# A change to a kernel

A Trainium2 kernel in Tile. Each change is traced through the code before it is run; then its result is given, and at the end why.

## The inputs

From the reference program:

~~~python
D_MODEL = 1024
BATCH = 1
SEQ = 256
DEPTH = 2
HEAD_DIM = 64
ROT_DIM = HEAD_DIM // 4
ROPE_THETA = 500000.0
DIL_GROUPS = ((128, 1), (512, 4), (2048, 16))
HEADS_PER_DIL_GROUP = 2
N_HEADS_A = len(DIL_GROUPS) * HEADS_PER_DIL_GROUP
N_HEADS_B = 6
N_HEADS_M = 4
MOBA_BLOCK = 256
MOBA_TOPK = 3
MOBA_Q_CHUNK = 32
N_MEM = 256
D_FF = 4 * D_MODEL
N_BRANCH = 3
WIDTH_A = N_HEADS_A * HEAD_DIM
WIDTH_A_OUT = HEADS_PER_DIL_GROUP * HEAD_DIM
WIDTH_B = N_HEADS_B * HEAD_DIM
WIDTH_M = N_HEADS_M * HEAD_DIM
D_IN = 3 * WIDTH_A + 3 * WIDTH_B + WIDTH_M + N_BRANCH * D_MODEL
RMS_EPS = 1e-6
NEG_INF = -1e30
kernel_name = 'hybrid_dilated_moba_memory_block'
_drawn_inputs = setup_inputs
def setup_inputs(seed: int = 0) -> dict:
    key = jax.random.key(seed)
    ks = jax.random.split(key, 16)
    def nrm(k, shape, fan_in):
        return jax.random.normal(k, shape, jnp.float32) * (fan_in ** -0.5)
    def gain(k, shape):
        return 1.0 + 0.05 * jax.random.normal(k, shape, jnp.float32)
    return {
        'x': jax.random.normal(ks[0], (BATCH, SEQ, D_MODEL), jnp.float32),
        'mem': jax.random.normal(ks[1], (BATCH, N_MEM, D_MODEL), jnp.float32),
        'norm_mix': gain(ks[2], (DEPTH, D_MODEL)),
        'w_in': nrm(ks[3], (DEPTH, D_MODEL, D_IN), D_MODEL),
        'w_proj_a': nrm(ks[4], (DEPTH, WIDTH_A_OUT, D_MODEL), WIDTH_A_OUT),
        'w_proj_b': nrm(ks[5], (DEPTH, WIDTH_B, D_MODEL), WIDTH_B),
        'w_proj_m': nrm(ks[6], (DEPTH, WIDTH_M, D_MODEL), WIDTH_M),
        'w_out': nrm(ks[7], (DEPTH, D_MODEL, D_MODEL), D_MODEL),
        'norm_mem': gain(ks[8], (DEPTH, D_MODEL)),
        'w_mem_kv': nrm(ks[9], (DEPTH, D_MODEL, 2 * WIDTH_M), D_MODEL),
        'norm_mlp': gain(ks[10], (DEPTH, D_MODEL)),
        'w_up': nrm(ks[11], (DEPTH, D_MODEL, D_FF), D_MODEL),
        'w_down': nrm(ks[12], (DEPTH, D_FF, D_MODEL), D_FF),
        'norm_final': gain(ks[13], (D_MODEL,)),
    }
def setup_inputs(seed=0):
    import zlib
    import numpy as np
    out = dict(_drawn_inputs(seed))
    spreads = {}
    factors = {'norm_mix': 2.978, 'norm_mem': 8.0}
    for name, (base, spread) in spreads.items():
        noise = np.random.default_rng([zlib.crc32(name.encode()), seed]).standard_normal(out[name].shape)
        drawn = base * np.exp(spread * noise) if base else spread * noise
        out[name] = jnp.asarray(drawn.astype(out[name].dtype))
    for name, factor in factors.items():
        out[name] = (out[name] * factor).astype(out[name].dtype)
    return out
~~~

## The kernel

This version passes the check below. Parts that the changes do not touch are left out, as marked.

~~~python
from collections import deque
from contextlib import ExitStack
import numpy as np
import concourse.bass as bass
import concourse.tile as tile
from concourse import mybir
from concourse.masks import make_identity
from concourse._compat import with_exitstack
F32 = mybir.dt.float32
F32R = mybir.dt.float32r
BF16 = mybir.dt.bfloat16
AF = mybir.ActivationFunctionType
# ... lines 13 to 15 left out
P = 128
D = 1024
S = 256
KT = D // P
DEPTH = 2
HD = 64
NMEM = 256
# ... lines 23 to 25 left out
WA, WB, WM = 384, 384, 256
OB = 3 * WA
OM = OB + 3 * WB
OG = OM + WM
SHUF = list(range(8, 16)) + list(range(0, 8)) + list(range(16, 32))
QK_SCALE = HD ** -0.5
LOOK = 3
@with_exitstack
def hybrid_kernel(ctx, tc, x, xT, mem, memT, gains, g_final, rope, masks, w_in, w_pa, w_pb, w_pm,
                  w_out, w_mkv, w_up, w_down, out):
    nc = tc.nc
    pool = ctx.enter_context(tc.tile_pool(name="sb", bufs=1))
    psp = ctx.enter_context(tc.tile_pool(name="ps", bufs=1, space=PSUM))
# ... lines 39 to 41 left out
    def ps():
        b = free_banks.popleft()
        t = psp.tile([P, 512], F32, tag=f"b{b}", name=f"ps_b{b}", bufs=1)
        bank_of[id(t)] = (b, t)
        return t
    def pf(t):
        free_banks.append(bank_of.pop(id(t))[0])
    def sb(shape, dt, tag, bufs):
        return pool.tile(shape, dt, tag=tag, name=tag, bufs=bufs)
    f32 = lambda ap: ap.bitcast(F32)
# ... lines 52 to 59 stand in the diff
    xT3 = xT.rearrange("(k p) t -> p k t", p=P)
    xs = sb([P, 2, D], F32, "x", 1)
    rp = sb([P, 2, S], F32, "rope", 1)
    mask = sb([P, 4, 384], BF16, "mask", 1)
    units = []
    groups = []
    raws, split = {}, {}
    state = {"dma": 0, "split": 0, "slot": 0}
    def unit(srcs, kk, n, subs, emits):
        u = len(units)
        units.append((srcs, kk, n))
        k0 = 0
        for c, e in zip(subs, emits):
            groups.append({"u": u, "k0": k0, "c": c, "n": n, "emit": e,
                           "pe": [], "pre": [], "post": []})
            k0 += c
        assert k0 == kk and kk * n <= 2048
    def dma_to(u):
        while state["dma"] <= min(u, len(units) - 1):
            srcs, kk, n = units[state["dma"]]
            t = sb([P, 2048], F32, "raw", 3)
            v = t[:, :kk * n].rearrange("p (k n) -> p k n", k=kk)
            k0 = 0
            for ap, c in srcs:
                nc.sync.dma_start(v[:, k0:k0 + c, :], ap)
                k0 += c
            raws[state["dma"]] = v
            state["dma"] += 1
# ... lines 88 to 102 left out
    def defer(d, fn):
        groups[state["slot"] + d]["post"].append(fn)
# ... lines 105 to 110 left out
    def split_gain(hi, lo, src, g):
        nc.scalar.activation(hi, src, AF.Copy, scale=g)
        nc.vector.scalar_tensor_tensor(lo, src, g, f32(hi), op0=ALU.mult, op1=ALU.subtract)
# ... lines 114 to 116 left out
    L = [dict() for _ in range(DEPTH)]
    def mean_square(ss, n):
        ms = sb([P, 2], F32, "ms", 2)
        if n == 2:
            tot = sb([P, 2], F32, "sstot", 2)
            nc.vector.tensor_tensor(tot, ss[:, :, 0], ss[:, :, 1], op=ALU.add)
        else:
            tot = ss
        nc.vector.tensor_scalar(ms, tot, 1.0 / D, EPS, op0=ALU.mult, op1=ALU.add)
        return ms
    def rstd_of(ms, name, bufs=2):
        r = sb([P, 2], F32, name, bufs)
        nc.gpsimd.tensor_tensor(r, ms, neghalf, op=ALU.pow)
        return r
    def bcast_rows(r):
        p = ps()
        for t in range(2):
            nc.tensor.transpose(p[:, t * P:(t + 1) * P], r[:, t:t + 1].to_broadcast([P, P]), ident)
        return p
    def row_tables(l, r):
# ... lines 137 to 175 stand in the diff
        nc.vector.stream_shuffle(sh, p[:, :S], SHUF)
        nc.gpsimd.tensor_tensor(sh, sh, sinr, op=ALU.mult)
        nc.gpsimd.tensor_tensor(c, c, sh, op=ALU.add)
        return c
    def scaled_evac(p, rbc):
        c = sb([P, S], F32, "rc", 6)
        nc.vector.tensor_tensor(c, rbc, p, op=ALU.mult)
        return c
    def qk_unit(l, col, kind, key0, rope_it, act, wsrc, ntile, rows_key):
        st = {}
        def emit(first, last, ks):
            def f(hi, lo):
                tiles = act()
                if first:
                    st["p"] = [ps() for _ in range(ntile)]
                for i in range(ntile):
                    for c, k in enumerate(ks):
                        ah, al = tiles[k // 4]
                        mm3(st["p"][i][:, :S], hi[:, c, i * P:(i + 1) * P],
                            lo[:, c, i * P:(i + 1) * P], ah[:, k % 4, :], al[:, k % 4, :],
# ... lines 196 to 202 stand in the diff
                                f_ = scaled_evac(st["p"][i][:, :S], rows_key())
                            pf(st["p"][i])
                            fn = split_q if kind == "q" else split_k
                            defer(1 + i, lambda fn=fn, i=i, f_=f_: fn(l, (key0, i), f_))
                    return ev
            return f
        n = ntile * P
        if ntile == 3:
            def half(h, cut=(2, 2)):
                k0 = 4 * h
                ks = [k0 + sum(cut[:i]) for i in range(len(cut))]
                unit([(wsrc[:, k0:k0 + 4, col:col + n], 4)], 4, n, cut,
                     [emit(k == 0, k + c == KT, list(range(k, k + c))) for k, c in zip(ks, cut)])
            return half
        unit([(wsrc[:, :, col:col + n], 8)], 8, n, [4, 4],
             [emit(True, False, [0, 1, 2, 3]), emit(False, True, [4, 5, 6, 7])])
    def v_unit(l, col, n, act, wsrc, key, rows):
        st = {}
        nh = n // HD
        def emit(first, last, ks):
            def f(hi, lo):
# ... lines 224 to 232 left out
                if last:
                    def ev():
                        r = rows()
                        for t in range(2):
                            v = sb([P, nh, 2, HD], F32R, "V" + key[0], 2)
                            src = st["p"][t][:, :n].rearrange("p (h d) -> p h d", h=nh)
                            nc.scalar.activation(v[:, :nh, 0, :], src, AF.Copy, scale=r[:, t:t + 1])
                            nc.vector.scalar_tensor_tensor(
                                v[:, :nh, 1, :], src, r[:, t:t + 1], f32(v[:, :nh, 0, :]),
                                op0=ALU.mult, op1=ALU.subtract)
                            L[l]["V", key, t] = v
                            pf(st["p"][t])
                    return ev
            return f
        if n == 384:
            for h in range(2):
                k0 = 4 * h
                unit([(wsrc[:, k0:k0 + 4, col:col + n], 4)], 4, n, [2, 2],
                     [emit(h == 0, False, [k0, k0 + 1]), emit(False, h == 1, [k0 + 2, k0 + 3])])
        else:
            unit([(wsrc[:, :, col:col + n], 8)], 8, n, [4, 4],
                 [emit(True, False, [0, 1, 2, 3]), emit(False, True, [4, 5, 6, 7])])
    HEADS = ([("a", g, j) for j in range(2) for g in range(3)] + [("m", m // 2, m % 2) for m in range(4)]
             + [("b", b // 2, b % 2) for b in range(6)])
    def h_scores(l, i):
        br, pr, j = HEADS[i]
        q = L[l]["q", (br, pr)]
        ka, kb = L[l]["k", (br, pr)]
# ... lines 261 to 270 stand in the diff
        if br == "m":
            mx = sb([P, 2], F32, "mx", 3)
            nc.vector.reduce_max(mx, p.rearrange("p (t k) -> p t k", t=2), axis=AX.X)
            L[l]["sm", i] = p
        else:
            if br == "b" or pr == 0:
                L[l]["mxt"] = sb([P, 2, 3], F32, "mxt", 3)
            mt = L[l]["mxt"]
            g = pr if br == "a" else 0
            typ = pr if br == "a" else 3
            sm = sb([P, 512], F32, "P", 5)
            for t, (o, n) in enumerate(((0, P), (P, S))):
                nc.vector.tensor_tensor_reduce(sm[:, o:o + n], p[:, o:o + n], mask[:, typ, o:o + n],
                                               1.0, -3.0e38, ALU.add, ALU.max, mt[:, t, g:g + 1])
            L[l]["sm", i] = sm
            pf(p)
            mx = None
            if br == "b":
                mx = mt[:, :, 0]
            elif pr == 2:
                mx = sb([P, 2], F32, "mx", 3)
# ... lines 292 to 315 stand in the diff
        if br == "a":
            tot = sb([P, 2], F32, "dtot", 3)
            nc.vector.reduce_sum(tot, den, axis=AX.X)
        else:
            tot = den[:, :, 0]
        rd = sb([P, 2], F32, "rd", 3)
        nc.vector.reciprocal(rd, tot)
        for ii in [i - 2, i - 1, i] if br == "a" else [i]:
            L[l]["rd", ii] = rd
    def h_norm(l, i):
        br, pr, j = HEADS[i]
        p, rd = L[l]["P", i], L[l]["rd", i]
        n0 = S if br == "m" else P
        for t, (o, n) in enumerate(((0, n0), (n0, S))):
            nc.vector.tensor_scalar(p[:, o:o + n], p[:, o:o + n], rd[:, t:t + 1], None, op0=ALU.mult)
    def h_transpose(l, i):
        br, pr, j = HEADS[i]
# ... lines 333 to 335 left out
        for src, dst in blocks:
            nc.tensor.transpose(t[:, dst:dst + P], p[:, src:src + P], ident)
        L[l]["T", i] = t
    def h_tevac(l, i):
        br, pr, j = HEADS[i]
        n = 512 if br == "m" else 384
        hi = sb([P, 512], F32R, "pth", 2)
        lo = sb([P, 512], F32R, "ptl", 2)
# ... lines 344 to 346 left out
    def h_pv(l, i):
        br, pr, j = HEADS[i]
        hi, lo = L[l]["PT", i]
# ... lines 350 to 353 left out
        first, last = br != "a" or pr == 0, br != "a" or pr == 2
        for kt in range(2):
            v = L[l]["V", br, kt][:, h, :, :].rearrange("p a d -> p (a d)")
            if br == "m" or kt == 0:
                oc, c = slice(0, S), slice(kt * S, kt * S + S)
            else:
                oc, c = slice(P, S), slice(S, S + P)
            nc.tensor.matmul(o[:, oc], lhsT=v, rhs=hi[:, c], start=first and kt == 0, stop=False)
            nc.tensor.matmul(o[:, oc], lhsT=v, rhs=lo[:, c], start=False, stop=last and kt == 1)
        L[l]["O", i] = o
    def h_out(l, i):
        br, pr, j = HEADS[i]
        o = L[l]["O", i]
        key = ("oT", br, 0 if br == "a" else pr)
        if j == 0:
# ... lines 369 to 375 stand in the diff
        if j == 1:
            def f():
                hi = sb([P, S], F32R, "oh", 6)
                lo = sb([P, S], F32R, "ol", 6)
                split_plain(hi, lo, of)
# ... lines 381 to 392 stand in the diff
        qa = qk_unit(l, 0, "q", "a", True, hT, win, 3, None)
        ka = qk_unit(l, WA, "k", "a", True, hT, win, 3, None)
        if l == 0:
            qa(0, (1, 1, 2))
        else:
            qa(0)
        ka(0)
# ... lines 400 to 418 stand in the diff
                b = {}
                def emit(first, last, ks, br=br, n=n, b=b):
# ... lines 421 to 428 stand in the diff
                                ah, al = st["hT"][k // 4]
                                mm3(b["p"][t], ah[:, k % 4, tt], al[:, k % 4, tt], hi[:, c, :],
                                    lo[:, c, :], k == 0, k == KT - 1)
                        if last:
                            fn = AF.Copy if b["raw"] else AF.Sigmoid
# ... lines 434 to 475 stand in the diff
            rs = lambda w: w.rearrange("(k p) n -> p k n", p=P)[:, :, nn]
            b = {}
            def gemm(pt, key, t, hi, lo, c, start, stop):
# ... lines 479 to 524 stand in the diff
                    for c in range(4):
                        nc.tensor.transpose(p[:, c * P:(c + 1) * P],
                                            st["y", n][t][:, c * P:(c + 1) * P], ident)
                    if t == 0:
                        st["yT", n] = (sb([P, 4, S], F32R, "ahi", 2), sb([P, 4, S], F32R, "alo", 2))
                    hi, lo = st["yT", n]
                    tt = slice(t * P, (t + 1) * P)
# ... lines 532 to 539 stand in the diff
            for n in range(2):
                def emit(first, last, ks, half=half, n=n):
                    def f(hi, lo):
                        if first and half == 0:
                            for t in range(2):
                                acc[t, n] = ps()
                        for t in range(2):
                            tt = slice(t * P, (t + 1) * P)
                            for c, k in enumerate(ks):
                                ah, al = st["yT", k // 4]
                                mm3(acc[t, n], ah[:, k % 4, tt], al[:, k % 4, tt], hi[:, c, :],
# ... lines 551 to 557 stand in the diff
                                    residual(l, "mlp", acc, 0, 0, None)
                                    residual(l, "mlp", acc, 1, 0, None)
# ... lines 560 to 565 stand in the diff
                unit([(wo3[:, k0:k0 + 4, n * 512:(n + 1) * 512], 4)], 4, 512, [2, 2],
# ... lines 567 to 572 stand in the diff
        dacc = {}
# ... lines 574 to 581 stand in the diff
            else:
                nc.scalar.activation(tt.rearrange("p a t -> p (a t)"), p[0], AF.Relu)
            for t in p:
                pf(t)
            nc.scalar.activation(uh, tt, AF.Square)
            nc.vector.tensor_tensor(sq, tt, tt, op=ALU.mult)
            nc.vector.tensor_sub(ul, sq, f32(uh))
            us[c] = (uh, ul)
        def up_first():
            b = {}
            def emit(ks):
                def f(hi, lo):
                    if ks[0] == 0:
                        b["p"] = [ps() for _ in range(4)]
                    for i in range(4):
                        for cc, k in enumerate(ks):
                            ah, al = st["mlpT"][k // 4]
                            mm3(b["p"][i][:, :S], hi[:, cc, i * P:(i + 1) * P],
                                lo[:, cc, i * P:(i + 1) * P], ah[:, k % 4, :], al[:, k % 4, :],
                                k == 0, k == KT - 1)
                    if ks[-1] == KT - 1:
                        def ev():
                            for c in range(2):
                                up_evac(c, b["p"][2 * c:2 * c + 2])
                        return ev
                return f
# ... lines 608 to 613 left out
            def emit(last):
                def f(hi, lo):
                    if not last:
                        b["w"] = (hi, lo)
                        return None
                    p = ps()
                    for i in range(2):
                        for (wh, wl), k0 in ((b["w"], 0), ((hi, lo), 4)):
                            ah, al = st["mlpT"][k0 // 4]
                            for cc in range(4):
                                mm3(p[:, i * S:(i + 1) * S], wh[:, cc, i * P:(i + 1) * P],
                                    wl[:, cc, i * P:(i + 1) * P], ah[:, cc, :], al[:, cc, :],
                                    k0 + cc == 0, k0 + cc == KT - 1)
                    return lambda: up_evac(c, [p])
                return f
            unit([(wu[:, :, c * 256:(c + 1) * 256], 8)], 8, 256, [4, 4], [emit(False), emit(True)])
        def down_unit(c, n):
            whole = c == 7 and n == 1 and l == DEPTH - 1
            b = {}
            def mms(t, ks, hi, lo):
                tt = slice(t * P, (t + 1) * P)
                for cc, k in enumerate(ks):
                    uh, ul = us[2 * c + k // 2]
                    mm3(dacc[t, n], uh[:, k % 2, tt], ul[:, k % 2, tt], hi[:, cc, :],
                        lo[:, cc, :], c == 0 and k == 0, c == 7 and k == 3)
            def emit(ks, first, last):
                def f(hi, lo):
                    if c == 0 and first:
                        for t in range(2):
                            dacc[t, n] = ps()
                    if whole and first:
                        b["w"] = (ks, hi, lo)
                        return None
                    fin = last and c == 7
                    for t in range(2):
                        if whole:
                            mms(t, *b["w"])
# ... lines 651 to 659 stand in the diff
                            if n == 0:
                                residual(l, "next", dacc, 0, 0, st["r2"])
                                residual(l, "next", dacc, 1, 0, st["r2"])
                                if l + 1 == DEPTH:
                                    start_out()
                            else:
                                residual(l, "next", dacc, 1, 1, st["r2"])
                                if l + 1 < DEPTH:
# ... lines 668 to 673 stand in the diff
            unit([(wsrc, 4)], 4, 512, [2, 2], [emit([0, 1], True, False), emit([2, 3], False, True)])
        up_first()
        up_unit(2)
        for c in range(8):
            down_unit(c, 0)
# ... lines 679 to 686 stand in the diff
        if r2 is None:
            nc.vector.tensor_tensor(xx, xx, acc[t, n], op=ALU.add)
        else:
            nc.vector.scalar_tensor_tensor(xx, acc[t, n], r2[:, t:t + 1], xx, op0=ALU.mult,
                                           op1=ALU.add)
        pf(acc[t, n])
        key = (l, what)
        if key not in rs_state:
            rs_state[key] = sb([P, 2, 2], F32, "ss", 2)
        square_sum(xx, rs_state[key][:, t, n:n + 1])
    def feat_half(l, what, n):
        dst = "mlpT" if what == "mlp" else "hT"
        ll = l if what == "mlp" else l + 1
# ... lines 700 to 702 left out
        hi = sb([P, 4, S], F32R, "ahi", 2)
        lo = sb([P, 4, S], F32R, "alo", 2)
# ... lines 705 to 731 left out
    def start_out():
        ss = rs_state[DEPTH - 1, "next"]
# ... lines 734 to 736 left out
            o = sb([P, 512], F32, "P", 5)
            nc.vector.tensor_tensor(o, xs[:, t, :512], gfin[0][:, :512], op=ALU.mult)
            fin[t] = (m0, o)
    def finish_out(t):
        ss = rs_state[DEPTH - 1, "next"]
# ... lines 742 to 744 left out
        o1 = sb([P, 512], F32, "P", 5)
        nc.vector.tensor_tensor(o1, xs[:, t, 512:], gfin[0][:, 512:], op=ALU.mult)
        nc.vector.scalar_tensor_tensor(ms, ss[:, t, 1:2], 1.0 / D, m0, op0=ALU.mult, op1=ALU.add)
        nc.gpsimd.tensor_tensor(r, ms, neghalf[:, 0:1], op=ALU.pow)
        nc.vector.tensor_scalar(o1, o1, r, None, op0=ALU.mult)
        nc.sync.dma_start(out[t * P:(t + 1) * P, 512:], o1)
        nc.scalar.activation(o0, o0, AF.Copy, scale=r)
        nc.scalar.dma_start(out[t * P:(t + 1) * P, :512], o0)
    mem_state = {}
    def mem_rows_load():
        mem_state["m"] = sb([P, 2, D], F32, "raw", 3)
        nc.sync.dma_start(mem_state["m"], mem.rearrange("(t p) d -> p t d", p=P))
    def mem_stats():
        ss = sb([P, 2], F32, "ss0", 2)
        m = mem_state["m"]
        for t in range(2):
            square_sum(m[:, t, :], ss[:, t:t + 1])
        mem_state["rstd"] = rstd_of(mean_square(ss, 1), "mrstd", 1)
    def mem_rows():
        p = bcast_rows(mem_state["rstd"])
        rbc = sb([P, S], F32, "mrbc", 1)
        nc.scalar.activation(rbc, p[:, :S], AF.Copy)
# ... lines 767 to 810 stand in the diff
    split_to(1)
    first_operand(2)
    first_operand(3)
    split_to(LOOK - 1)
    def first_stats():
        ss = sb([P, 2], F32, "ss0", 2)
        for t in range(2):
            square_sum(xs[:, t, :], ss[:, t:t + 1])
# ... lines 819 to 838 stand in the diff
        for f in g["pe"]:
            f()
        if "mid" in g:
            g["mid"]()
# ... lines 843 to 848 stand in the diff
        for f in g["post"]:
            f()
        if ev is not None:
            ev()
def _rope_tables():
    f = np.float32
    half = 8
    inv = (f(1.0) / (f(500000.0) ** (np.arange(0, 2 * half, 2, dtype=f) / f(2 * half)))).astype(f)
# ... lines 857 to 870 left out
    for win, dil in ((128, 1), (512, 4), (2048, 16)):
# ... lines 872 to 886 left out
    gains = np.concatenate([np.asarray(inputs[n]) for n in ("norm_mix", "norm_mem", "norm_mlp")], 0)
    gains = c(gains.reshape(3 * DEPTH, KT, P).transpose(2, 0, 1))
# ... lines 889 to 904 left out
~~~

## The check

Each version is built for the chip and then run in the instruction-level simulator with its race detector on. The run must end, and the outputs must be finite and agree with the reference within bounds. A version can fail by a data race, a semaphore race, a deadlock, NaN or inf, wrong values, a read of memory that it has not written, or a refusal by the build. The simulator fills memory that was never written with NaN and refuses most reads of bytes that still belong to an earlier tile. Tile gives a tile its slot at its first write; tiles of one tag take their slots in the order in which the code first writes them, while other ready work may be reordered; a deadlock over slots is found when the kernel is built.

## Change 1, to the kernel above

~~~diff
--- before.py
+++ after.py
@@ -52,8 +52,6 @@
     ident = sb([P, P], F32, "ident", 1)
     neghalf = sb([P, 2], F32, "neghalf", 1)
     nc.gpsimd.memset(neghalf, -0.5)
-    warm = sb([P, 2], F32, "warm", 1)
-    nc.scalar.activation(warm, neghalf, AF.Exp)
     make_identity(nc, ident)
     gain = sb([P, 3 * DEPTH, KT], F32, "gain", 1)
     xT_raw = [sb([P, 2, S], F32, "P", 5) for _ in range(KT // 2)]
@@ -137,39 +135,37 @@
         p = bcast_rows(r)
         cosr = sb([P, S], F32, "cosr", 1)
         sinr = sb([P, S], F32, "sinr", 1)
-        rbc = sb([P, S], F32, "rbc", 1)
         nc.vector.tensor_tensor(cosr, rp[:, 0, :], p[:, :S], op=ALU.mult)
         nc.vector.tensor_tensor(sinr, rp[:, 1, :], p[:, :S], op=ALU.mult)
-        nc.scalar.activation(rbc, p[:, :S], AF.Copy)
         pf(p)
-        L[l]["tables"] = (cosr, sinr, rbc)
+        L[l]["tables"] = (cosr, sinr)
+        rq = sb([P, 2], F32, "rq", 2)
+        nc.vector.tensor_scalar(rq, r, QK_SCALE, None, op0=ALU.mult)
+        L[l]["rq"] = rq
     def square_sum(src, acc):
         w = 1
         for d in src.shape[1:]:
             w *= d
         junk = sb([P, 1024], BF16, "P", 5)
         nc.scalar.activation(junk[:, :w], src, AF.Square, accum_out=acc)
-    def pair_tiles(l, key):
-        return [sb([P, 2, S], F32R, "qk", 12) for _ in range(3)] if key[0] == "k" else None
     def split_q(l, key, qf):
-        q = sb([P, 2, S], F32R, "qk", 12)
+        q = sb([P, 2, S], F32R, "qk", 11)
         L[l]["q", key] = q
         for j in range(2):
             a, b = slice(64 * j, 64 * j + 64), slice(64 - 64 * j, 128 - 64 * j)
             nc.scalar.activation(q[a, j, :], qf[a, :], AF.Copy)
             nc.vector.tensor_sub(q[b, j, :], qf[a, :], f32(q[a, j, :]))
     def split_k(l, key, kf):
-        ka = sb([P, 2, S], F32R, "qk", 12)
-        kb = sb([P, 2, S], F32R, "qk", 12)
+        ka = sb([P, 2, S], F32R, "qk", 11)
+        kb = sb([P, S], F32R, "kb", 5)
         L[l]["k", key] = (ka, kb)
         for j in range(2):
             a, b = slice(64 * j, 64 * j + 64), slice(64 - 64 * j, 128 - 64 * j)
             nc.scalar.activation(ka[a, j, :], kf[a, :], AF.Copy)
             nc.scalar.activation(ka[b, j, :], kf[a, :], AF.Copy)
-            nc.vector.tensor_sub(kb[a, j, :], kf[a, :], f32(ka[a, j, :]))
-            nc.vector.tensor_sub(kb[b, j, :], kf[a, :], f32(ka[a, j, :]))
+            nc.vector.tensor_sub(kb[a, :], kf[a, :], f32(ka[a, j, :]))
     def rope_evac(l, p):
-        cosr, sinr, _ = L[l]["tables"]
+        cosr, sinr = L[l]["tables"]
         c = sb([P, S], F32, "rc", 6)
         sh = sb([P, S], F32, "rs", 3)
         nc.vector.tensor_tensor(c, cosr, p[:, :S], op=ALU.mult)
@@ -196,7 +192,14 @@
                             k == 0, k == KT - 1)
                 if last:
                     def ev():
+                        if "tables" not in L[l] and l == 0 and rope_it:
+                            defer(1, ev)
+                            return
                         for i in range(ntile):
+                            if key0 == "m" and kind == "q":
+                                split_q(l, (key0, i), st["p"][i][:, :S])
+                                pf(st["p"][i])
+                                continue
                             if rope_it:
                                 f_ = rope_evac(l, st["p"][i])
                             else:
@@ -261,10 +264,11 @@
         p = ps()
         L[l]["S", i] = p
         n0 = S if br == "m" else P
+        a = slice(64 * j, 64 * j + 64)
         for t, (o, n) in enumerate(((0, n0), (n0, S))):
             qt = q[:, j, t * P:(t + 1) * P]
             nc.tensor.matmul(p[:, o:o + n], lhsT=qt, rhs=ka[:, j, :n], start=True, stop=False)
-            nc.tensor.matmul(p[:, o:o + n], lhsT=qt, rhs=kb[:, j, :n], start=False, stop=True)
+            nc.tensor.matmul(p[:, o:o + n], lhsT=qt[a, :], rhs=kb[a, :n], start=False, stop=True)
     def h_max(l, i):
         br, pr, j = HEADS[i]
         p = L[l]["S", i]
@@ -292,24 +296,28 @@
                 nc.vector.reduce_max(mx, mt, axis=AX.X)
         if mx is not None:
             nm = sb([P, 2], F32, "nm", 3)
-            nc.vector.tensor_scalar(nm, mx, -QK_SCALE, None, op0=ALU.mult)
+            if br == "m":
+                nc.vector.scalar_tensor_tensor(nm, mx, -1.0, L[l]["rq"], op0=ALU.mult, op1=ALU.mult)
+            else:
+                nc.vector.tensor_scalar(nm, mx, -QK_SCALE, None, op0=ALU.mult)
             L[l]["nm", i] = nm
-    def h_softmax(l, i):
+    def h_exp(l, i, last):
         br, pr, j = HEADS[i]
-        nm = L[l]["nm", i]
-        idx = [i - 2, i - 1, i] if br == "a" else [i]
-        den = sb([P, 2, 3], F32, "den", 3)
+        nm = L[l]["nm", last]
+        if br != "a" or pr == 0:
+            L[l]["den", last] = sb([P, 2, 3], F32, "den", 3)
+        g = pr if br == "a" else 0
+        den = L[l]["den", last]
         n0 = S if br == "m" else P
-        for g, ii in enumerate(idx):
-            src = L[l]["sm", ii]
-            dst = sb([P, 512], F32, "P", 5) if br == "m" else src
-            for t, (o, n) in enumerate(((0, n0), (n0, S))):
-                nc.scalar.activation(dst[:, o:o + n], src[:, o:o + n], AF.Exp, bias=nm[:, t:t + 1],
-                                     scale=QK_SCALE, accum_out=den[:, t, g:g + 1])
-            L[l]["P", ii] = dst
-            if br == "m":
-                pf(src)
-        L[l]["den", i] = den
+        src = L[l]["sm", i]
+        dst = sb([P, 512], F32, "P", 5) if br == "m" else src
+        for t, (o, n) in enumerate(((0, n0), (n0, S))):
+            nc.scalar.activation(dst[:, o:o + n], src[:, o:o + n], AF.Exp, bias=nm[:, t:t + 1],
+                                 scale=L[l]["rq"][:, t:t + 1] if br == "m" else QK_SCALE,
+                                 accum_out=den[:, t, g:g + 1])
+        L[l]["P", i] = dst
+        if br == "m":
+            pf(src)
     def h_den(l, i):
         br, pr, j = HEADS[i]
         den = L[l]["den", i]
@@ -369,7 +377,7 @@
             L[l][key + ("f",)] = sb([P, S], F32, "of", 2)
         of = L[l][key + ("f",)]
         a, b = slice(64 * j, 64 * j + 64), slice(64 - 64 * j, 128 - 64 * j)
-        tmp = sb([P, S], F32, "ot", 2)
+        tmp = sb([P, S], F32, "ot", 1)
         nc.scalar.activation(tmp[a, :], o[b, :S], AF.Copy)
         nc.vector.tensor_tensor(of[a, :], tmp[a, :], o[a, :S], op=ALU.add)
         pf(o)
@@ -381,12 +389,18 @@
                 L[l][key] = (hi, lo)
             defer(1, f)
     ACT_H = [None, None]
+    def mem_units(l, kv):
+        wkv = w_mkv[l].rearrange("(k p) n -> p k n", p=P)
+        mT = lambda: L[l]["mT"]
+        if kv == "k":
+            L[l]["g_mem"] = len(groups)
+            qk_unit(l, 0, "k", "m", False, mT, wkv, 2, lambda: mem_state["rbc"])
+        else:
+            v_unit(l, WM, WM, mT, wkv, "m", lambda: mem_state["rstd"])
     def layer(l):
         st = L[l]
         win = w_in[l].rearrange("(k p) n -> p k n", p=P)
-        wkv = w_mkv[l].rearrange("(k p) n -> p k n", p=P)
         hT = lambda: st["hT"]
-        mT = lambda: st["mT"]
         rows = lambda: st["rstd"]
         g0 = len(groups)
         st["g0"] = g0
@@ -400,19 +414,32 @@
         st["g_h1"] = len(groups)
         qa(1)
         ka(1)
-        base = len(groups) + 2
+        at = {}
         v_unit(l, 2 * WA, WA, hT, win, "a", rows)
-        st["g_mem"] = len(groups)
-        qk_unit(l, 0, "k", "m", False, mT, wkv, 2, lambda: mem_state["rbc"])
-        v_unit(l, WM, WM, mT, wkv, "m", lambda: mem_state["rstd"])
-        qk_unit(l, OM, "q", "m", False, hT, win, 2, lambda: st["tables"][2])
-        for col, kind in ((OB, "q"), (OB + WB, "k")):
+        at["va"] = len(groups)
+        gate_units = []
+        def b_units(col, kind):
             u = qk_unit(l, col, kind, "b", True, hT, win, 3, None)
             u(0)
             u(1)
-        v_unit(l, OB + 2 * WB, WB, hT, win, "b", rows)
-        last_exp = base + 34
+            at[kind + "b"] = len(groups)
+        def rest_units():
+            gate_units[0]()
+            qk_unit(l, OM, "q", "m", False, hT, win, 2, None)
+            b_units(OB, "q")
+            if l == 0:
+                mem_units(l, "k")
+                mem_units(l, "v")
+            gate_units[1]()
+            b_units(OB + WB, "k")
+            gate_units[2]()
+            v_unit(l, OB + 2 * WB, WB, hT, win, "b", rows)
+            at["vb"] = len(groups)
+            for u in gate_units[3:]:
+                u()
+            at["end"] = len(groups)
         raw_blocks = []
+        n_raw = 4
         for n in range(2):
             for br in range(3):
                 col = OG + br * D + n * 512
@@ -421,8 +448,6 @@
                     def f(hi, lo):
                         if first:
                             b["p"] = [ps() for _ in range(2)]
-                            if "gate" not in st:
-                                st["gate"] = sb([P, 3, 2, D], F32, "gate", 1)
                         for t in range(2):
                             tt = slice(t * P, (t + 1) * P)
                             for c, k in enumerate(ks):
@@ -434,42 +459,33 @@
                             def ev():
                                 for t in range(2):
                                     nc.scalar.activation(
-                                        st["gate"][:, br, t, n * 512:(n + 1) * 512], b["p"][t], fn,
+                                        gate(br, t, n), b["p"][t], fn,
                                         scale=st["rstd"][:, t:t + 1])
                                     pf(b["p"][t])
                             return ev
                     return f
-                for h in range(2):
-                    k0 = 4 * h
-                    unit([(win[:, k0:k0 + 4, col:col + 512], 4)], 4, 512, [2, 2],
-                         [emit(h == 0, False, [k0, k0 + 1]), emit(False, h == 1, [k0 + 2, k0 + 3])])
-                b["raw"] = len(groups) - 1 <= last_exp
+                def block(emit=emit, col=col):
+                    for h in range(2):
+                        k0 = 4 * h
+                        unit([(win[:, k0:k0 + 4, col:col + 512], 4)], 4, 512, [2, 2],
+                             [emit(h == 0, False, [k0, k0 + 1]), emit(False, h == 1, [k0 + 2, k0 + 3])])
+                b["raw"] = len(gate_units) < n_raw
                 if b["raw"]:
                     raw_blocks.append((br, n))
-        def late_sigmoid():
-            for br, n in raw_blocks:
-                for t in range(2):
-                    g = st["gate"][:, br, t, n * 512:(n + 1) * 512]
-                    nc.scalar.activation(g, g, AF.Sigmoid)
-        groups[last_exp + 1]["post"].append(late_sigmoid)
-        T0 = [base + 6 + 2 * i for i in range(16)]
-        S0 = [base, base + 1, base + 2, base + 6, base + 7, base + 9] + [t - 5 for t in T0[6:]]
-        add = lambda g, w, fn, i: groups[g][w].append(lambda: fn(l, i))
-        for i in range(16):
-            add(S0[i], "pe", h_scores, i)
-            add(S0[i], "post", h_max, i)
-            if i in (2, 5) or i >= 6:
-                add(S0[i] + 1, "post", h_softmax, i)
-                add(S0[i] + 2, "post", h_den, i)
-        for i in range(16):
-            add(T0[i] - 1, "post", h_norm, i)
-        for i in range(16):
-            add(T0[i], "pe", h_transpose, i)
-            add(T0[i], "post", h_tevac, i)
-            add(T0[i] + 3, "pe", h_pv, i)
-            if i in (2, 5) or i >= 6:
-                add(T0[i] + 3, "post", h_out, i)
-        assert T0[15] + 4 < len(groups)
+                gate_units.append(block)
+        rest_units()
+        def gate(br, t, n):
+            if br == 0:
+                if "gate0" not in st:
+                    st["gate0"] = sb([P, 2, D], F32, "gate0", 1)
+                return st["gate0"][:, t, n * 512:(n + 1) * 512]
+            if "gate12" not in st:
+                st["gate12"] = sb([P, 2, 2, D], F32, "gate12", 1)
+            return st["gate12"][:, br - 1, t, n * 512:(n + 1) * 512]
+        def late_sigmoid(br, n):
+            for t in range(2):
+                g = gate(br, t, n)
+                nc.scalar.activation(g, g, AF.Sigmoid)
         wa, wb, wm, wo = w_pa[l], w_pb[l], w_pm[l], w_out[l]
         for n in range(2):
             nn = slice(n * 512, (n + 1) * 512)
@@ -479,46 +495,49 @@
                 oh, ol = st["oT", key[0], key[1]]
                 tt = slice(t * P, (t + 1) * P)
                 mm3(pt, oh[:, tt], ol[:, tt], hi[:, c, :], lo[:, c, :], start, stop)
-            def e1(hi, lo, b=b):
-                b["b"] = [ps() for _ in range(2)]
-                for t in range(2):
-                    for c in range(2):
-                        gemm(b["b"][t], ("b", c), t, hi, lo, c, c == 0, False)
-            def e2(hi, lo, b=b, n=n):
-                b["a"] = [ps(), ps()]
+            def e1(hi, lo, b=b, n=n):
+                b["m"] = [ps() for _ in range(2)]
                 b["y"] = []
-                for t in range(2):
-                    gemm(b["b"][t], ("b", 2), t, hi, lo, 0, False, True)
-                    gemm(b["a"][t], ("a", 0), t, hi, lo, 1, True, True)
-                def ev():
-                    for t in range(2):
-                        y = sb([P, 512], F32, "P", 5)
-                        z = sb([P, 512], F32, "P", 5)
-                        nc.vector.tensor_tensor(y, st["gate"][:, 1, t, n * 512:(n + 1) * 512],
-                                                b["b"][t], op=ALU.mult)
-                        nc.vector.tensor_tensor(z, st["gate"][:, 0, t, n * 512:(n + 1) * 512],
-                                                b["a"][t], op=ALU.mult)
-                        pf(b["b"][t])
-                        pf(b["a"][t])
-                        nc.gpsimd.tensor_tensor(y, y, z, op=ALU.add)
-                        b["y"].append(y)
-                return ev
-            def e3(hi, lo, b=b, n=n):
-                b["m"] = [ps(), ps()]
                 for t in range(2):
                     for c in range(2):
                         gemm(b["m"][t], ("m", c), t, hi, lo, c, c == 0, c == 1)
                 def ev():
                     for t in range(2):
-                        z = sb([P, 512], F32, "P", 5)
-                        nc.vector.tensor_tensor(z, st["gate"][:, 2, t, n * 512:(n + 1) * 512],
+                        y = sb([P, 512], F32, "P", 5)
+                        nc.vector.tensor_tensor(y, gate(2, t, n),
                                                 b["m"][t], op=ALU.mult)
                         pf(b["m"][t])
+                        b["y"].append(y)
+                return ev
+            def e2(hi, lo, b=b, n=n):
+                b["a"] = [ps(), ps()]
+                b["b"] = [ps(), ps()]
+                for t in range(2):
+                    gemm(b["a"][t], ("a", 0), t, hi, lo, 0, True, True)
+                    gemm(b["b"][t], ("b", 0), t, hi, lo, 1, True, False)
+                def ev():
+                    for t in range(2):
+                        z = sb([P, 512], F32, "P", 5)
+                        nc.vector.tensor_tensor(z, gate(0, t, n),
+                                                b["a"][t], op=ALU.mult)
+                        pf(b["a"][t])
+                        nc.gpsimd.tensor_tensor(b["y"][t], b["y"][t], z, op=ALU.add)
+                return ev
+            def e3(hi, lo, b=b, n=n):
+                for t in range(2):
+                    for c in range(2):
+                        gemm(b["b"][t], ("b", 1 + c), t, hi, lo, c, False, c == 1)
+                def ev():
+                    for t in range(2):
+                        z = sb([P, 512], F32, "P", 5)
+                        nc.vector.tensor_tensor(z, gate(1, t, n),
+                                                b["b"][t], op=ALU.mult)
+                        pf(b["b"][t])
                         nc.vector.tensor_tensor(b["y"][t], b["y"][t], z, op=ALU.add)
                     st["y", n] = b["y"]
                 return ev
-            unit([(rs(wb), 3), (rs(wa), 1)], 4, 512, [2, 2], [e1, e2])
-            unit([(rs(wm), 2)], 2, 512, [2], [e3])
+            unit([(rs(wm), 2), (rs(wa), 1), (rs(wb)[:, :1], 1)], 4, 512, [2, 2], [e1, e2])
+            unit([(rs(wb)[:, 1:], 2)], 2, 512, [2], [e3])
             def y_transpose(n=n):
                 for t in range(2):
                     p = ps()
@@ -532,8 +551,7 @@
                     split_plain(hi[:, :, tt], lo[:, :, tt], p.rearrange("p (c t) -> p c t", c=4))
                     pf(p)
             st["yTf", n] = y_transpose
-        g_y0 = len(groups) - 2
-        groups[g_y0]["mid"] = lambda: st["yTf", 0]()
+        groups[-1]["pe"].append(lambda: st["yTf", 0]())
         acc = {}
         wo3 = wo.rearrange("(k p) n -> p k n", p=P)
         for half in range(2):
@@ -551,7 +569,6 @@
                                     lo[:, c, :], k == 0, k == KT - 1)
                             if t == 0 and last and half == 1 and n == 1:
                                 residual(l, "mlp", acc, 0, 1, None)
-                                feat_half(l, "mlp", 0)
                         if last and half == 1:
                             def ev():
                                 if n == 0:
@@ -560,6 +577,7 @@
                                 else:
                                     residual(l, "mlp", acc, 1, 1, None)
                                     finish_stats(l, "mlp")
+                            ev.urgent = n == 1
                             return ev
                     return f
                 k0 = 4 * half
@@ -567,6 +585,7 @@
                      [emit(True, False, [k0, k0 + 1]), emit(False, True, [k0 + 2, k0 + 3])])
                 if half == 0 and n == 1:
                     groups[-2]["mid"] = lambda: st["yTf", 1]()
+        groups[-1]["pe"].append(lambda: feat_half(l, "mlp", 0))
         wu = w_up[l].rearrange("(k p) n -> p k n", p=P)
         wd = w_down[l]
         us = {}
@@ -574,8 +593,8 @@
         def up_evac(c, p):
             tt = sb([P, 2, S], F32, "P", 5)
             sq = sb([P, 2, S], F32, "P", 5)
-            uh = sb([P, 2, S], F32R, "qk", 12)
-            ul = sb([P, 2, S], F32R, "qk", 12)
+            uh = sb([P, 2, S], F32R, "qk", 11)
+            ul = sb([P, 2, S], F32R, "qk", 11)
             if len(p) == 2:
                 for i in range(2):
                     nc.scalar.activation(tt[:, i, :], p[i][:, :S], AF.Relu)
@@ -651,9 +670,7 @@
                         mms(t, ks, hi, lo)
                         if fin and n == 1 and t == 0:
                             residual(l, "next", dacc, 0, 1, st["r2"])
-                            if l + 1 < DEPTH:
-                                feat_half(l, "next", 0)
-                            else:
+                            if l + 1 == DEPTH:
                                 finish_out(0)
                     if fin:
                         def ev():
@@ -668,6 +685,7 @@
                                     finish_stats(l, "next")
                                 else:
                                     finish_out(1)
+                        ev.urgent = n == 1
                         return ev
                 return f
             wsrc = wd[c * 512:(c + 1) * 512, n * 512:(n + 1) * 512].rearrange("(k p) n -> p k n", p=P)
@@ -679,8 +697,44 @@
             if 2 * c + 3 < 16:
                 up_unit(2 * c + 3)
             down_unit(c, 1)
+            if c == 4 and l + 1 < DEPTH:
+                mem_units(l + 1, "k")
+                mem_units(l + 1, "v")
             if 2 * c + 4 < 16:
                 up_unit(2 * c + 4)
+        va, e = at["va"], at["end"]
+        first = va + 8 if l == 0 else va + 6
+        T0 = [first + 2 * i for i in range(6)]
+        T0 += [e - 20 + d for d in (0, 2, 4, 5)] if l else [va + 20 + 2 * i for i in range(4)]
+        T0 += [e - 13 + 2 * i for i in range(6)]
+        S0 = [first + d for d in (-6, -5, -4, -1, 0, 2)]
+        S0 += [t - 5 for t in T0[6:10]] + [t - 4 for t in T0[10:]]
+        dens = {}
+        add = lambda g, w, fn, i, *a: groups[g][w].append(lambda: fn(l, i, *a))
+        for i in range(16):
+            add(S0[i], "pe", h_scores, i)
+            add(S0[i], "post", h_max, i)
+            if i in (2, 5):
+                add(S0[i] + 1, "post", h_exp, i - 2, i)
+                add(S0[i] + 1, "post", h_exp, i - 1, i)
+                add(S0[i] + 2, "post", h_exp, i, i)
+                add(S0[i] + 3, "post", h_den, i)
+                dens.update({ii: S0[i] + 3 for ii in range(i - 2, i + 1)})
+            elif i >= 6:
+                add(S0[i] + 1, "post", h_exp, i, i)
+                add(S0[i] + 2, "post", h_den, i)
+                dens[i] = S0[i] + 2
+        last_exp = S0[15] + 1
+        for d, blk in enumerate(raw_blocks):
+            groups[last_exp + 1 + 2 * d]["post"].append(lambda blk=blk: late_sigmoid(*blk))
+        for i in range(16):
+            add(max(T0[i] - 2, dens[i]), "post", h_norm, i)
+        for i in range(16):
+            add(T0[i], "pe", h_transpose, i)
+            add(T0[i], "post", h_tevac, i)
+            add(T0[i] + 3, "pe", h_pv, i)
+            if i in (2, 5) or i >= 6:
+                add(T0[i] + 3, "post", h_out, i)
     rs_state = {}
     def residual(l, what, acc, t, n, r2):
         xx = xs[:, t, n * 512:(n + 1) * 512]
@@ -767,44 +821,49 @@
         pf(p)
         mem_state["rbc"] = rbc
     def mem_load(l):
-        raw = sb([P, KT, NMEM], F32, "raw", 3)
+        raw = sb([P, KT, NMEM], F32, "gate0", 1)
         nc.sync.dma_start(raw, memT.rearrange("(k p) t -> p k t", p=P))
         mem_state["raw"] = raw
-    def mem_operand(l, half):
-        if half == 0:
-            mem_state["g"] = sb([P, 2, KT, NMEM], F32R, "gate", 1)
-        g = mem_state["g"]
-        for k in range(4 * half, 4 * half + 4):
+    def mem_operand(l, k0):
+        if k0 == 0:
+            g = sb([P, 2, KT, NMEM], F32R, "gate12", 1)
+            L[l]["mg"] = g
+            L[l]["mT"] = [(g[:, 0, :4, :], g[:, 1, :4, :]), (g[:, 0, 4:, :], g[:, 1, 4:, :])]
+        g = L[l]["mg"]
+        for k in (k0, k0 + 1):
             split_gain(g[:, 0, k, :], g[:, 1, k, :], mem_state["raw"][:, k, :],
                        gain[:, DEPTH + l, k:k + 1])
-        L[l]["mT"] = [(g[:, 0, :4, :], g[:, 1, :4, :]), (g[:, 0, 4:, :], g[:, 1, 4:, :])]
     gfin = []
     def load_gfin():
-        t = sb([P, D], F32, "gate", 1)
+        t = sb([P, D], F32, "gate0", 1)
         nc.sync.dma_start(t, bass.AP(tensor=g_final.tensor, offset=g_final.offset,
                                      ap=[[0, P], [1, D]]))
         gfin.append(t)
     for l in range(DEPTH):
         layer(l)
-    nc.scalar.dma_start(gain, gains)
     srcs, kk, n = units[0]
-    first = sb([P, 2048], F32, "raw", 3)[:, :kk * n].rearrange("p (k n) -> p k n", k=kk)
-    for i in range(2):
-        nc.scalar.dma_start(xT_raw[i], xT3[:, 2 * i:2 * i + 2, :])
-    for i in range(2):
-        nc.sync.dma_start(first[:, 2 * i:2 * i + 2, :], srcs[0][0][:, 2 * i:2 * i + 2, :])
-    raws[0] = first
+    raws[0] = sb([P, 2048], F32, "raw", 3)[:, :kk * n].rearrange("p (k n) -> p k n", k=kk)
     state["dma"] = 1
+    for k, c in ((0, 1), (1, 1), (2, 2)):
+        nc.sync.dma_start(xT_raw[k // 2][:, k % 2:k % 2 + c, :], xT3[:, k:k + c, :])
+        nc.sync.dma_start(raws[0][:, k:k + c, :], srcs[0][0][:, k:k + c, :])
+        if k == 0:
+            nc.sync.dma_start(gain, gains)
     dma_to(1)
     for i in range(2, 4):
-        nc.scalar.dma_start(xT_raw[i], xT3[:, 2 * i:2 * i + 2, :])
+        nc.sync.dma_start(xT_raw[i], xT3[:, 2 * i:2 * i + 2, :])
+    dma_to(2)
+    for t in range(2):
+        nc.sync.dma_start(xs[:, t, :], x.rearrange("(t p) d -> p t d", p=P)[:, t, :])
     nc.sync.dma_start(rp, rope)
+    dma_to(3)
     nc.sync.dma_start(mask, masks)
-    nc.scalar.dma_start(xs, x.rearrange("(t p) d -> p t d", p=P))
     L[0]["hT"] = [(sb([P, 4, S], F32R, "ahi", 2), sb([P, 4, S], F32R, "alo", 2)) for _ in range(2)]
     def first_operand(k):
         hi, lo = L[0]["hT"][k // 4]
         split_gain(hi[:, k % 4, :], lo[:, k % 4, :], xT_raw[k // 2][:, k % 2, :], gain[:, 0, k:k + 1])
+    warm = sb([P, 2], F32, "warm", 1)
+    nc.scalar.activation(warm, neghalf, AF.Exp)
     first_operand(0)
     split_to(0)
     first_operand(1)
@@ -819,20 +878,19 @@
         L[0]["rstd"] = rstd_of(mean_square(ss, 1), "rstd")
     for k in range(4, KT):
         groups[1 + k // 6]["post"].append(lambda k=k: first_operand(k))
-    groups[2]["post"].append(first_stats)
-    groups[5]["mid"] = lambda: row_tables(0, L[0]["rstd"])
-    groups[4]["pre"].append(mem_rows_load)
-    groups[8]["post"].append(mem_stats)
-    groups[5]["pre"].append(lambda: mem_load(0))
-    groups[10]["post"].append(lambda: mem_operand(0, 0))
-    groups[11]["post"].append(lambda: mem_operand(0, 1))
-    groups[12]["mid"] = mem_rows
-    g1 = L[1]["g0"]
+    groups[4]["pre"].append(first_stats)
+    groups[7]["mid"] = lambda: row_tables(0, L[0]["rstd"])
+    g1, gm = L[1]["g0"], [L[l]["g_mem"] for l in range(DEPTH)]
+    groups[gm[0] - 7]["pre"].append(mem_rows_load)
+    groups[gm[0] - 4]["post"].append(mem_stats)
+    groups[gm[0] + 1]["mid"] = mem_rows
+    for l in range(DEPTH):
+        groups[gm[l] - 10]["pre"].append(lambda l=l: mem_load(l))
+        for k in range(0, KT, 2):
+            groups[gm[l] - 6 + k // 2]["post"].append(lambda l=l, k=k: mem_operand(l, k))
+    groups[g1 - 1]["pe"].append(lambda: feat_half(0, "next", 0))
     groups[g1 + 2]["pe"].append(lambda: feat_half(0, "next", 1))
     groups[g1 + 5]["mid"] = lambda: row_tables(1, L[1]["rstd"])
-    groups[g1 - 24]["pre"].append(lambda: mem_load(1))
-    groups[g1 - 20]["post"].append(lambda: mem_operand(1, 0))
-    groups[g1 - 18]["post"].append(lambda: mem_operand(1, 1))
     groups[len(groups) - 20]["pre"].append(load_gfin)
     for j, g in enumerate(groups):
         state["slot"] = j
@@ -843,6 +901,9 @@
         ev = g["emit"](*split.pop(j))
         for f in g["pre"]:
             f()
+        if ev is not None and getattr(ev, "urgent", False):
+            ev()
+            ev = None
         split_to(j + LOOK)
         if j + LOOK + 1 < len(groups):
             dma_to(groups[j + LOOK + 1]["u"] + 1)
~~~

### Trace

**Step 1. Hunks.**
- `warm` moves later.
- `row_tables` drops `rbc` and adds `rq` [P,2].
- `qk` goes 12→11. `kb` becomes its own tag, [P,S] with 5 bufs.
- A `rope_it` evacuation defers itself until `tables` exists. The m queries split straight from PSUM.
- `h_scores` second matmul uses 64 rows. `h_max`/`h_exp` apply `rq` for m heads.
- `ot` goes 2→1. `mem_units` can be placed in another layer.
- Units are reordered. `gate` becomes `gate0` (8 KiB) and `gate12` (16 KiB).
- Projection order becomes m, a, b. `yT`, `feat_half` and urgent evacuations move. T0/S0 are rebuilt.
- Memory loads use tags `gate0`/`gate12`. The prologue DMAs go to sync.

**Step 2. Group numbers.** Layer 0: qa(0) 0–2, ka(0) 3–4, qa(1) 5–6, ka(1) 7–8, va 9–12, so `va`=13. Gate0 is 13–16, qm 17–18, qb 19–22, mem k 23–24 (`gm[0]`=23), mem v 25–26, gate1 27–30, kb 31–34, gate2 35–38, vb 39–42, gates 43–54, `end`=55. Layer 1, relative to g1: va=12, qm 16–17, qb 18–21, gate1 22–25, kb 26–29, vb 34–37, end 50.

**Step 3. Deferred evacuation.** Are the tables there in time? qa's `ev` falls at slot 6, and `row_tables` runs at `groups[7]["mid"]`. `defer(1, ev)` puts it in slot 7 `post`, after the mid, so it finds `tables`. Banks at that mid are 3 (q) + 3 (k) + 1 = 7. The length of `free_banks` is in left-out lines; PSUM itself has eight banks. Q splits land in 8–10 and k splits in 9–11. The first scores are at `first-6` = 15. `rc` peaks at 6 of 6, or fewer once slot 8 has run its split.

**Step 4. Score algebra.** `q[a,j]` is the high part and `q[b,j]` the low part; both halves of `ka` hold k's high part. The first matmul gives (qh+ql)·kh. The second, `qt[a, :]` with `kb[a, :n]`, gives qh·kl. Only ql·kl is dropped, a second-order remainder. `kb[a, :]` for j=0 and 1 covers all 128 partitions. Both operands start at 0 or 64, which are legal row positions. The Trainium skill warns of different row tiles writing one bank at once. A bank belongs to one head and j is fixed within it, so the half-height matmuls share a row tile; the full-height ones span every row group, and the page does not treat that mixture separately. It also says matmuls start and complete in program order. A small doubt stays.

**Step 5. The m queries.** `split_q(l, (key0, i), st["p"][i][:, :S])` has ScalarE read PSUM and VectorE take one PSUM input plus one SBUF input, both on partitions `a`. One PSUM tensor input is legal. The row factor moves to exp: `scale=L[l]["rq"][:, t:t+1]`, bias `(mx*-1)*rq`. `rq` is rstd·QK_SCALE and positive, so the maximum commutes. It is written at slot 7 (layer 1: g1+5), and the first m score is at 28 (layer 1: 25). The remaining `scaled_evac` is the memory key's, with `mem_state["rbc"]`, written at mid 24 ahead of slot 24's `ev`.

**Step 6. Does `gate0` lock?** `mem_load(0)` writes the `gate0` slot at `gm-10` = 13. The gate evacuation `gate(0, t, 0)` first writes the gate tile at slot 16. Yet `mem_operand` reads `raw` at 17, 18, 19, 20. So the new tile's first write stands in the code before the old tile's last reads. A cycle would need `mem_operand` to depend on that evacuation. It takes the raw DMA, `gain`, and a `gate12` slot nobody has held; its vector half also takes the scalar half. No PSUM bank or P tile enters. First writes stay in code order (raw, then gate), and other ready work may overtake the waiting ACT instruction. The memory DMA waits at most on earlier sync traffic, whose raw slots free through splits that do not need the gate. No cycle, though the design leans on reordering.

For `gate12`, operands are written 17–20, read 23–26, and the gate tile is first written at 30. Layer 1's memory load falls in layer 0's MLP, after e2/e3 read the gates, and is consumed before layer 1's gates. `load_gfin` comes after the last gate reads.

**Step 7. `qk` and `kb` slots.** Layer 0: a uses 6, qm 2, qb 3 from slot 23: 11 even with no release. Memory keys at 25–26 need two more; a-pairs are released at scores 20, 21, 23. kb at 35–37 makes at most 10. Tag `kb`: 3+2, then the b pairs at 35 reuse a's.

In the MLP, `mem_units(1)` follows down(4,1): us10/us11 4 + memory 2 + us12 2 + us13 2 = 10. us14 would make 12, but down(5,1), emitted before up_unit(14), releases four without needing us14. Layer 1: memory 2 + a 6 + qm 2 = 10; qb splits from 22, after a's last score at 20. No lock.

**Step 8. Tag P, 5 slots.** Scores at 15, 16, 17, 20, 21, 23; transposes 21, 23, …, 31. Slot 19's two junk tiles make 5 and end by themselves. At slots 20, 21 and 23 live tiles are 4. m tiles appear at 29, 31, 33, 35, with transposes 33–39. In projection, two y of n=0 and two of n=1 leave one for z, freed by the GpSimd add; y0 is transposed at slot 60.

**Step 9. Softmax order.** Head 2: exp at 18, 18, 19; denominator 20; norm of head 0 at `max(19, 20)`=20, appended after `h_den`; transpose 21. Head 5: denominator 26, norm of head 3 at 26, transpose 27. Head 10: 38, 39, 40, norm 40, transpose 42. In layer 1 head 0 has denominator 17, transpose 18. Values: m `V` comes at 26 with first use 36; b `V` at 42 with first use 45.

**Step 10. Projections.** The weight split 2+1+1 and 2 matches the `e1`/`e2`/`e3` indices (k-tiles of wm 2, wa 1, wb 3). The b accumulation starts in `e2` with start True and ends in `e3` in its own banks. The last b output: `h_out` at 55, split at 56, `e3` at 57. Late sigmoids at 50, 52, 54, 56 cover (0,0), (1,0), (2,0), (0,1); their uses are 56, 57, 55, 59. Layer 1 shifts: 45, 47, 49, 51 against 51, 52, 50, 54. Each sigmoid comes first.

**Step 11. Moved features and banks.** Urgent `ev` runs before `pe`, so the accumulators are freed before `feat_half`. It reads half n=0, whose residual came two groups earlier. The inside of `finish_stats` is left out. Heavy bank slots: 31 and 33 give about 6, layer 1 slot 28 gives 6, MLP with memory keys 4+2. None exceeds eight.

**Step 12. Prologue and space.** `xT_raw[0]` is filled by two DMAs, `raws[0]` by three (1+1+2 of kk=4). `dma_to(3)` waits on a raw slot that splits 0–2 free, and those splits need no later DMA; `mask` behind it is first read at 15. Space moves by −1 −2 −1 +5 = about +1 KiB, plus small `rq`. The split tiles' tag is left out, so no total can be formed.

**Step 13. Weighing.** No certain fault was found. The riskiest access is the `gate0` reuse, closed by `split_gain(...)` in `mem_operand` needing nothing from the gate. Residual doubts are the unprinted space total, the 64-row matmul, and `finish_stats`. A pass is expected.

Verdict before the run: it passes the check (chance of passing: 77 in 100).

### Result

The version deadlocked.

~~~text
DeadlockException: Deadlock detected!
Tile gate0_584 (needed by I-585, InstActivation from kernel.py::461) is waiting for a slot of tag 'gate0' (without tag= or offset=, a tile's tag is its name) of pool 'sb' (bufs=1); all of that tag's slots are held by gate0_507.
Tile raw_622 (needed by I-623, InstDMACopy from kernel.py::82) is waiting for a slot of tag 'raw' (without tag= or offset=, a tile's tag is its name) of pool 'sb' (bufs=3); all of that tag's slots are held by raw_513, raw_552, raw_575.
Tile ps_b0_725 (needed by I-726, InstMatmult from kernel.py::270) is waiting for a slot of tag 'b0' of pool 'ps' (bufs=1); all of that tag's slots are held by ps_b0_493.
If the tiles on a line above must be live at the same time, raise bufs= for their tag or give some of them another tag.
  line 962, in kernel: with tile.TileContext(nc) as tc:
~~~

## Trying a fix

Tile gate0_584, for a ScalarE gate evacuation, lacks the one slot of `gate0`, held by gate0_507, layer 0's memory load from slot 13. The change evacuates its first gate block at slot 16, but `mem_operand` reads that load at 17 to 20, also on ScalarE. The other lines fit a waiting evacuation that stops ScalarE: `raw_513`, by recount units 19-20, needs the split written at slot 17, so `raw_622` waits; the gate accumulator `ps_b0_493` stays unread, so the score's `ps_b0_725` waits. Step 6 relied on later work overtaking. A repair must place every read of the load before slot 16's evacuation. Moving load and operands keeps the unit order; another buffer would cost space. `gate12` is already read before its gate evacuation.

~~~diff
--- before.py
+++ after.py
@@ -886,7 +886,7 @@
     groups[gm[0] + 1]["mid"] = mem_rows
     for l in range(DEPTH):
-        groups[gm[l] - 10]["pre"].append(lambda l=l: mem_load(l))
+        groups[gm[l] - 16]["pre"].append(lambda l=l: mem_load(l))
         for k in range(0, KT, 2):
-            groups[gm[l] - 6 + k // 2]["post"].append(lambda l=l, k=k: mem_operand(l, k))
+            groups[gm[l] - 12 + k // 2]["post"].append(lambda l=l, k=k: mem_operand(l, k))
     groups[g1 - 1]["pe"].append(lambda: feat_half(0, "next", 0))
     groups[g1 + 2]["pe"].append(lambda: feat_half(0, "next", 1))
~~~

Layer 0 now loads at slot 7 and reads at 11 to 14, two slots before the evacuation, so the old tile needs nothing behind the new one. `gate12` is still unused then. Layer 1's load moves six groups earlier but stays inside the MLP, after the last gate reads. Buffer counts do not change. The remaining risk is a second slot wait later in the rebuilt schedule, or a space total that rests on left-out lines; a pass is likelier than not. Chance of passing: 74 in 100.

The patched version passed the check.

The pass confirms that reading the load in groups 11 to 14 cures the fault for the check; the patched version was not run on a chip. It gives up the later load, now group 7 instead of 13. "A repair must place every read of the load before slot 16's evacuation" is too strong: another tag for the memory tile would also end the shared wait, if the space that it costs is there. That a waiting evacuation stops ScalarE, and the split order, rest on left-out lines or inference. The "units 19-20" of `raw_513` are groups 19-20, which are one unit.

## Why change 1 failed

By the slot rules under The check, a tile gets its slot at its first write; the slot of a one-slot tag can then pass on only after every access to the old tile. Here the kernel enters `tc.manual_schedule()`, in the left-out lines, so each engine issues in the written order and does not pass over an instruction waiting for a slot. Before the change the memory sat in "raw", loaded in group 5 and read in groups 10 and 11, so it held no slot that a gate tile waited for.

On a chip. The build stops while the instructions are being ordered, so no program exists and nothing reaches a chip.

The trace in hindsight. Step 6 found the place: "the new tile's first write stands in the code before the old tile's last reads". It then closed it with "other ready work may overtake the waiting ACT instruction". That reordering is not permitted here, since the kernel enters `tc.manual_schedule()` in the left-out lines, and nothing printed showed that ScalarE would pass over an instruction waiting for its slot. Checking only the data and the slots that `mem_operand` needs left out the engine that its `split_gain` calls share with the gate evacuation.

Step 13 repeated the closure by naming this the riskiest access and forecasting a pass. The group numbers of step 2 hold. Step 11 is wrong where it says "Urgent `ev` runs before `pe`": in each group the `pe` functions run first, then `emit`, and the urgent `ev` only after that. So `feat_half` for half n=0 precedes the urgent evacuation of its own group; this has no part in the deadlock.

To carry over. When a change makes a tile wait for a slot that another tile holds, list the group of every access to the old tile and of the new tile's first write. If an access is traced later, on the engine of that write or dependent on later work of that engine, `tc.manual_schedule()` orders that engine, and no other slot of the tag can come free before, expect a deadlock, because the engine issues in the written order.
